# A change to a kernel

A Trainium2 kernel in Tile for eight cores. Each change is traced through the code before it is run; then its result is given, and at the end why.

## The inputs

From the reference program:

~~~python
D_MODEL = 1024
BATCH = 1
SEQ = 512
DEPTH = 1
N_HEADS = 8
HEAD_DIM = 64
N_KV_GROUPS = 2
HEADS_PER_GROUP = N_HEADS // N_KV_GROUPS
ATTN_WIDTH = N_HEADS * HEAD_DIM
KV_WIDTH = N_KV_GROUPS * HEAD_DIM
CMP_BLOCK = 32
CMP_STRIDE = 16
CMP_HIDDEN = 128
SEL_BLOCK = 64
SEL_TOP = 16
WINDOW = 512
Q_CHUNK = 64
FORCE_BONUS = 1.0e4
NEG_INF = -1.0e30
CONV_CH = 512
CONV_WIDTH = 31
FFN_DIM = 2816
FFN_CONV_WIDTH = 3
NORM_EPS = 1e-6
IN_SIZES = (ATTN_WIDTH, KV_WIDTH, KV_WIDTH, KV_WIDTH, KV_WIDTH, KV_WIDTH, KV_WIDTH,
            3 * N_HEADS, 2 * CONV_CH, 2 * D_MODEL)
N_IN = sum(IN_SIZES)
kernel_name = "hybrid_nsa_conformer_convffn"
_drawn_inputs = setup_float32
def setup_float32(seed: int = 0) -> dict:
    key = jax.random.key(0)
    keys = jax.random.split(key, 32)
    counter = [0]
    f32 = jnp.float32
    def nxt():
        k = keys[counter[0]]
        counter[0] += 1
        return k
    def dense(shape, fan_in):
        return jax.random.normal(nxt(), shape, f32) * fan_in ** -0.5
    def gain(shape):
        return 1.0 + 0.05 * jax.random.normal(nxt(), shape, f32)
    def small(shape, scale=0.02):
        return scale * jax.random.normal(nxt(), shape, f32)
    L = DEPTH
    return {
        "x": jax.random.normal(nxt(), (BATCH, SEQ, D_MODEL), f32),
        "norm1_g": gain((L, D_MODEL)),
        "w_in": dense((L, D_MODEL, N_IN), D_MODEL),
        "cmp_pe_k": small((L, CMP_BLOCK, HEAD_DIM), 0.1),
        "cmp_pe_v": small((L, CMP_BLOCK, HEAD_DIM), 0.1),
        "cmp_k_w1": dense((L, CMP_BLOCK * HEAD_DIM, CMP_HIDDEN), CMP_BLOCK * HEAD_DIM),
        "cmp_k_w2": dense((L, CMP_HIDDEN, HEAD_DIM), CMP_HIDDEN),
        "cmp_v_w1": dense((L, CMP_BLOCK * HEAD_DIM, CMP_HIDDEN), CMP_BLOCK * HEAD_DIM),
        "cmp_v_w2": dense((L, CMP_HIDDEN, HEAD_DIM), CMP_HIDDEN),
        "w_attn_br": dense((L, ATTN_WIDTH, D_MODEL), ATTN_WIDTH),
        "conv_dw_w": dense((L, CONV_WIDTH, CONV_CH), CONV_WIDTH),
        "conv_dw_b": small((L, CONV_CH)),
        "conv_ln_g": gain((L, CONV_CH)),
        "conv_ln_b": small((L, CONV_CH)),
        "w_conv_br": dense((L, CONV_CH, D_MODEL), CONV_CH),
        "w_out": dense((L, D_MODEL, D_MODEL), D_MODEL),
        "norm2_g": gain((L, D_MODEL)),
        "ffn_w_up": dense((L, D_MODEL, 2 * FFN_DIM), D_MODEL),
        "ffn_dw_w": dense((L, FFN_CONV_WIDTH, 2 * FFN_DIM), FFN_CONV_WIDTH),
        "ffn_dw_b": small((L, 2 * FFN_DIM)),
        "ffn_w_down": dense((L, FFN_DIM, D_MODEL), FFN_DIM),
        "final_g": gain((D_MODEL,)),
    }
def setup_float32(seed=0):
    import zlib
    import numpy as np
    out = dict(_drawn_inputs(seed))
    spreads = {}
    factors = {'cmp_pe_k': 42.055,
     'cmp_pe_v': 3.037,
     'conv_dw_b': 3.883,
     'conv_ln_g': 2.867,
     'conv_ln_b': 8.0,
     'ffn_dw_b': 4.175,
     'cmp_k_w1': 2.701}
    for name, (base, spread) in spreads.items():
        noise = np.random.default_rng([zlib.crc32(name.encode()), seed]).standard_normal(out[name].shape)
        drawn = base * np.exp(spread * noise) if base else spread * noise
        out[name] = __import__('jax').numpy.asarray(drawn.astype(out[name].dtype))
    for name, factor in factors.items():
        out[name] = (out[name] * factor).astype(out[name].dtype)
    return out
def setup_inputs():
    return {k: jnp.asarray(v).astype(jnp.bfloat16) for k, v in setup_float32(0).items()}
~~~

## The kernel

This version passes the check below. Parts that the changes do not touch are left out, as marked.

~~~python
import numpy as np
import concourse.bass as bass
from concourse import mybir
from concourse.masks import make_identity
BF = mybir.dt.bfloat16
F32 = mybir.dt.float32
ACT = mybir.ActivationFunctionType
ALU = mybir.AluOpType
AX = mybir.AxisListType
GROUPS = [list(range(8))]
EPS = 1e-6
NEG = -1.0e30
def input_shard_spec():
    return {}
def kernel(tc, ins, outs):
    nc = tc.nc
    V, S, P, T = nc.vector, nc.scalar, nc.gpsimd, nc.tensor
    pid = nc.sync.partition_id()
    pidv = nc.vector.partition_id()
    grp = pid // 4
    lq = pid % 4
    x = ins["x"][0]
# ... lines 23 to 25 left out
    SYNC = mybir.DependencyInfo(mybir.DependencyClass.Sync, mybir.DependencyReason.DATA)
    with tc.sbuf_pool(name="c", bufs=1) as cp, tc.sbuf_pool(name="wk", bufs=3) as wk, \
         tc.psum_pool(name="ps", bufs=1) as pp:
        def mm_ps(shape, name, tag="mm", bufs=4):
            return pp.tile(shape, F32, name=name, tag=tag, bufs=bufs)
        def tr_ps(shape, name, dt=BF):
            return pp.tile(shape, dt, name=name, tag="tr", bufs=2)
        def sb(shape, name, dt=BF):
            return cp.tile(shape, dt, name=name)
        def w2k(shape, name, dt=F32):
            return wk.tile(shape, dt, name=name, tag="w2k", bufs=8)
        def ld(out, in_, after=None):
            i = nc.sync.dma_start(out=out, in_=in_)
            if after is not None:
                tc.add_manual_dep(i.ins, after.ins.name, SYNC, reason="keep the DMA queue short")
            return i
        zT = sb([128, 8, 64], "zT")
        oR = sb([128, 8, 64], "oR")
        gR = sb([128, 8, 2, 64], "gR")
# ... lines 45 to 49 left out
        with tc.collective(replica_groups=GROUPS,
                           shared_outs=[zT[0:64], oR[0:64], gR[:], hidR[:], h2T[0][:], h2T[1][:], r2B[:]] + [d[:] for d in dnR] + [fin[:]],
                           sems=12) as cc, tc.manual_schedule():
            sem = list(cc.sems)
            def xchg(dst, src, **kw):
                s = sem.pop(0)
                inc = cc.remote_dma_broadcast_einops(dst, src, remote_sem=s, **kw)
                cc.wait_inc(s, inc, acquire=[dst])
            xr = [wk.tile([128, 1024], BF, name=f"xr{i}", tag="xr", bufs=4) for i in range(4)]
# ... lines 59 to 63 left out
            w_gm = sb([128, 8, 256], "w_gm")
            g8 = sb([8, 128], "g8")
            slope = sb([128, 1], "slope", F32)
# ... lines 67 to 70 left out
            vec = sb([24, 128], "vec")
            fw = sb([8, 352], "fw")
            x_own = sb([64, 1024], "x_own")
            w_cb = sb([128, 4, 1024], "w_cb")
            w_at = sb([128, 4, 1024], "w_at")
            w_ot = sb([128, 8, 1024], "w_ot")
# ... lines 77 to 108 left out
            ld(w_gm[:], w_in[:, :, bass.ds(pid * 256 + 2328, 256)])
            def ld_rows(t, nm, i, after=None):
                ld(t[:, 2 * i:2 * i + 2, :], ins[nm][0].rearrange("(k p) n -> p k n", p=128)[:, 2 * i:2 * i + 2, :], after)
            def ld_up(i, after):
                for av in range(2):
                    ld(w_up[:, 2 * i:2 * i + 2, av, :],
                       ins["ffn_w_up"][0].rearrange("(k p) n -> p k n", p=128)[:, 2 * i:2 * i + 2, bass.ds(pid * 352 + 2816 * av, 352)], after)
# ... lines 116 to 122 left out
            ident = sb([128, 128], "ident")
# ... lines 124 to 138 left out
            po = pp.tile([64, 512], F32, name="ps_o", tag="acc", bufs=1)
# ... lines 140 to 150 left out
            master = sb([128, 512], "master", F32)
            r1 = sb([128, 4], "r1", F32)
            r1h = sb([128, 4], "r1h", F32)
            r1B = sb([128, 512], "r1B", F32)
            psr = pp.tile([128, 512], F32, name="ps_r", tag="u", bufs=1)
            def warm(n):
                for _ in range(n):
                    T.matmul(po[:], lhsT=wz[:, 0:64], rhs=wz[:], start=False, stop=False)
            def xtile(i):
                ps = tr_ps([128, 8, 128], "ps_xt")
                for k in range(8):
                    T.transpose(ps[:, k, :], xr[i][:, 128 * k:128 * k + 128], ident[:])
                V.tensor_tensor(hT[:, :, 128 * i:128 * i + 128], ps[:], g1T[:].unsqueeze(2).broadcast_to([128, 8, 128]), ALU.mult)
            def xscale(i):
                junk = w2k([128, 1024], "junk", BF)
                ss = sb([128, 1], f"ss{i}", F32)
                S.activation(junk[:], xr[i][:], ACT.Square, accum_out=ss[:])
                m = sb([128, 1], f"m1{i}", F32)
                P.tensor_scalar(m[:], ss[:], 1.0 / 1024, EPS, ALU.mult, ALU.add)
                P.tensor_tensor(r1[:, i:i + 1], m[:], nhalf[:, 0:1], ALU.pow)
                d = sb([128, 128], f"d1{i}", F32)
                P.tensor_scalar(d[:], ident[:], r1[:, i:i + 1], None, ALU.mult)
                return d
            def xbcast(i, d):
                T.matmul(psr[:, 128 * i:128 * i + 128], lhsT=ones32[:], rhs=d[:], start=True, stop=True)
            def proj(w, sl):
                n = sl.stop - sl.start
                ps = mm_ps([128, n], "ps_p")
                for k in range(8):
                    T.matmul(ps[:], lhsT=w(k), rhs=hT[:, k, sl], start=(k == 0), stop=(k == 7))
                return ps
            def pv(h):
                ps = mm_ps([128, 2, 131], "ps_v")
                for kt in range(2):
                    for k in range(8):
                        T.matmul(ps[:, kt, :], lhsT=hT[:, k, 256 * h + 128 * kt:256 * h + 128 * kt + 128], rhs=w_v[:, k, :], start=(k == 0), stop=(k == 7))
                for kt in range(2):
                    i = 2 * h + kt
                    S.activation(vR[:, i, :], ps[:, kt, 0:128], ACT.Copy, scale=r1[:, i:i + 1])
                    S.activation(gt[:, i, :], ps[:, kt, 128:131], ACT.Tanh, scale=r1h[:, i:i + 1])
            lc = lambda k: w_c[:, k, :, :].rearrange("p u c -> p (u c)")
            lqq = lambda k: w_q[:, k, :, :].rearrange("p u c -> p (u c)")
            lb = lambda k: w_b[:, k, :, :].rearrange("p u c -> p (u c)")
            lcv = lambda k: w_cv[:, k, :, :].rearrange("p u c -> p (u c)")
            H = [slice(0, 256), slice(256, 512)]
            FULL = slice(0, 512)
# ... lines 197 to 199 left out
            def attn_a(i):
                n = 128 * (i + 1)
                pss = []
                for b in range(2):
                    ps = mm_ps([128, 512], "ps_s")
                    T.matmul(ps[:, 0:n], lhsT=qd[64 * b:64 * b + 64, 128 * i:128 * i + 128], rhs=ksw[64 * b:64 * b + 64, 0:n], start=True, stop=True)
                    pss.append(ps)
                for b in range(2):
                    sneg = w2k([128, 512], "sneg")
                    nmx = wk.tile([128, 1], F32, name="nmx", bufs=8)
                    V.tensor_tensor_reduce(out=sneg[:, 0:n], in0=pss[b][:, 0:n], in1=master[:, 512 - n:512], scale=-1.0, scalar=3.0e38,
                                           op0=ALU.add, op1=ALU.min, accum_out=nmx[:])
                    pr = wk.tile([128, 512], BF, name="pr", bufs=6)
                    S.activation(pr[:, 0:n], sneg[:, 0:n], ACT.Exp, bias=nmx[:], scale=-1.0, accum_out=den[:, i, b:b + 1])
                    prs[i, b] = pr
            def attn_b(i):
                n = 128 * (i + 1)
                V.reciprocal(co[:, i, :], den[:, i, :])
                V.scalar_tensor_tensor(co[:, i, :], gt[:, i, 1:3], 1.0, co[:, i, :], ALU.add, ALU.mult)
                prT = []
                for b in range(2):
                    pq = wk.tile([128, 512], BF, name="pq", bufs=2)
                    V.tensor_scalar(pq[:, 0:n], prs[i, b][:, 0:n], co[:, i, b:b + 1], None, ALU.mult)
                    pst = tr_ps([128, 4, 128], "ps_pt")
                    for kt in range(i + 1):
                        T.transpose(pst[:, kt, :], pq[:, 128 * kt:128 * kt + 128], ident[:])
                    t = wk.tile([128, 4, 128], BF, name="prT", bufs=4)
                    if b == 0:
                        V.tensor_copy(t[:, 0:i + 1, :], pst[:, 0:i + 1, :])
                    else:
                        S.activation(t[:, 0:i + 1, :], pst[:, 0:i + 1, :], ACT.Copy)
                    prT.append(t)
                return prT
            def attn_c(i, prT):
                for b in range(2):
                    for kt in range(i + 1):
                        T.matmul(po[:, 128 * i:128 * i + 128], lhsT=vR[:, kt, 64 * b:64 * b + 64], rhs=prT[b][:, kt, :], start=False, stop=False)
            xtile(0)
            d0 = xscale(0)
            xtile(1)
            d1 = xscale(1)
            warm(1)
            xtile(2)
            d2 = xscale(2)
            S.activation(w_q[:, :, 1, :], w_q[:, :, 0, :], ACT.Copy)
            xbcast(0, d0)
            psc0 = proj(lc, H[0])
            xtile(3)
            xbcast(1, d1)
            S.activation(r1B[:, 0:256], psr[:, 0:256], ACT.Copy)
            d3 = xscale(3)
            V.tensor_tensor(ksw[:, H[0]], psc0[:], r1B[:, H[0]], ALU.mult)
            V.tensor_scalar(master[:], dist[:], slope[:], None, ALU.mult)
            P.affine_select(master[:], master[:], pattern=[[-1, 512]], base=384, channel_multiplier=1, compare_op=ALU.is_ge, fill=NEG)
            psq0 = proj(lqq, H[0])
            V.scalar_tensor_tensor(qd[:, H[0]], psq0[:], 0.125, r1B[:, H[0]], ALU.mult, ALU.mult)
            P.tensor_scalar(r1h[:], r1[:], 0.5, None, ALU.mult)
            P.tensor_copy(cw[:, 64:128], cw[:, 0:64])
            psc1 = proj(lc, H[1])
            attn_a(0)
            xbcast(2, d2)
            xbcast(3, d3)
            S.activation(r1B[:, 256:512], psr[:, 256:512], ACT.Copy)
            V.tensor_tensor(ksw[:, H[1]], psc1[:], r1B[:, H[1]], ALU.mult)
            psq1 = proj(lqq, H[1])
            attn_a(1)
            V.scalar_tensor_tensor(qd[:, H[1]], psq1[:], 0.125, r1B[:, H[1]], ALU.mult, ALU.mult)
            ps = tr_ps([128, 32], "ps_cw")
            T.transpose(ps[:], cw[:], ident[0:32, 0:32])
            cwT = sb([128, 32], "cwT", F32)
            V.tensor_copy(cwT[:], ps[:])
            id2 = sb([128, 64], "id2")
            for hh in range(2):
                P.tensor_scalar(id2[64 * hh:64 * hh + 64, :], ident[64 * hh:64 * hh + 64, 64 * hh:64 * hh + 64], 0.5, None, ALU.mult)
            for hh in range(2):
                n = 16 - hh
                P.tensor_tensor(dg[64 * hh:64 * hh + 64, 0:n, :], id2[64 * hh:64 * hh + 64, :].unsqueeze(1).broadcast_to([64, n, 64]),
                                cwT[64 * hh:64 * hh + 64, hh:31:2].unsqueeze(2).broadcast_to([64, n, 64]), ALU.mult)
            pv(0)
            pscv = proj(lcv, FULL)
            prT0 = attn_b(0)
            ps = tr_ps([128, 8], "ps_pe")
            T.transpose(ps[:], pe8[:], ident[0:8, 0:8])
            peT = sb([128, 8], "peT", F32)
            S.activation(peT[:], ps[:], ACT.Copy)
            prT1 = attn_b(1)
            ag = w2k([128, 512], "ag")
            V.tensor_tensor(ag[:], pscv[:], r1B[:], ALU.mult)
            thc = w2k([64, 512], "thc")
            S.activation(thc[:], ag[64:128, :], ACT.Tanh, scale=0.5)
            attn_a(2)
            V.scalar_tensor_tensor(z2[0:64, 30:542], thc[:], 1.0, ag[0:64, :], ALU.add, ALU.mult)
            V.tensor_copy(z2[64:128, 29:541], z2[0:64, 30:542])
            psb = proj(lb, FULL)
            V.tensor_tensor(kcv[:, 0:512], psb[:], r1B[:], ALU.mult)
            blk = sb([128, 8, 31], "blk")
            V.tensor_tensor(blk[:], kcv[:, bass.ds((pidv % 4) * 8, 496)].rearrange("p (n l) -> p l n", l=16)[:, 0:8, :],
                            peT[:].unsqueeze(2).broadcast_to([128, 8, 31]), ALU.add)
            pv(1)
            attn_c(0, prT0)
            attn_c(1, prT1)
            psh = [tr_ps([128, 31], "ps_h", F32) for i in range(2)]
            for l in range(8):
                for i in range(2):
# ... lines 304 to 306 left out
            hidev = V.tensor_copy(hidO[:, 1, :], psh[1][:])
            xchg(hidR[:], hidO[:].rearrange("p i n -> p (i n)"), repeat="R p n -> S p R n")
            ld_rows(w_ot, "w_out", 0, hidev)
            ld_rows(w_ot, "w_out", 1, hidev)
            attn_a(3)
            psd = mm_ps([128, 256], "ps_dw")
            for i in range(16):
                for h in range(2):
                    T.matmul(psd[64 * h:64 * h + 64, :], lhsT=dg[:, i, :], rhs=z2[:, 256 * h + 2 * i:256 * h + 2 * i + 256], start=(i == 0), stop=(i == 15))
            prT2 = attn_b(2)
            zO = sb([64, 512], "zO")
            for h in range(2):
                zev = S.activation(zO[:, 256 * h:256 * h + 256], psd[64 * h:64 * h + 64, :], ACT.Identity, bias=cwT[64 * h:64 * h + 64, 31:32])
            xchg(zT[0:64], zO[:], rearrange="R p (S f) -> S p R f")
            ld_rows(w_ot, "w_out", 2, zev)
            prT3 = attn_b(3)
            attn_c(2, prT2)
            attn_c(3, prT3)
            psg0 = proj(lambda k: w_gm[:, k, 0:128], FULL)
            distc = sb([128, 4, 31], "distc", F32)
            P.iota(distc[:], [[-128, 4], [16, 31]], base=31, channel_multiplier=-1, allow_small_or_imprecise_dtypes=True)
            mskc = sb([128, 4, 31], "mskc", F32)
            P.tensor_scalar(mskc[:], distc[:], 0.0, NEG, ALU.is_gt, ALU.mult)
            validc = sb([128, 4, 31], "validc", F32)
            P.tensor_scalar(validc[:], distc[:], 0.0, None, ALU.is_le)
            biasc = sb([128, 4, 31], "biasc", F32)
            V.scalar_tensor_tensor(biasc[:], distc[:], slope[:], mskc[:], ALU.mult, ALU.add)
            ps = tr_ps([128, 24], "ps_vec")
            T.transpose(ps[:], vec[:], ident[0:24, 0:24])
            vecT = sb([128, 24], "vecT", F32)
            S.activation(vecT[:], ps[:], ACT.Copy)
            g2T, gfT = vecT[:, 0:8], vecT[:, 8:16]
            lnT = sb([128, 8], "lnT", F32)
            P.tensor_scalar(lnT[:], vecT[:, 16:24], 0.5, None, ALU.mult)
            ps = tr_ps([128, 3, 8], "ps_fw")
            for i in range(3):
                m = 128 if i < 2 else 96
                T.transpose(ps[0:m, i, :], fw[:, 128 * i:128 * i + m], ident[0:8, 0:8])
            fwT = sb([128, 3, 8], "fwT", F32)
            S.activation(fwT[:, 0:2, :], ps[:, 0:2, :], ACT.Copy)
            S.activation(fwT[0:96, 2, :], ps[0:96, 2, :], ACT.Copy)
            fdg = sb([128, 3, 3, 128], "fdg")
            for t in range(3):
                m = 128 if t == 0 else 96
                i, av = (3 + t) // 2, (3 + t) % 2
                P.tensor_tensor(fdg[0:m, t, :, 0:m], ident[0:m, 0:m].unsqueeze(1).broadcast_to([m, 3, m]),
                                fwT[0:m, i, 4 * av:4 * av + 3].unsqueeze(2).broadcast_to([m, 3, m]), ALU.mult)
            hid = sb([128, 62], "hid", F32)
            V.tensor_reduce(hid[:], hidR[:, bass.ds((pidv // 4) * 4, 4), :].rearrange("p r n -> p n r"), AX.X, ALU.add)
            t1 = sb([128, 62], "t1", F32)
            V.tensor_tensor(t1[:], hid[:], hid[:], ALU.mult)
            V.tensor_scalar(t1[:], t1[:], 0.044715, 1.0, ALU.mult, ALU.add)
            V.tensor_tensor(t1[:], t1[:], hid[:], ALU.mult)
            S.activation(t1[:], t1[:], ACT.Tanh, scale=0.7978845608028654)
            ge = sb([128, 2, 31], "ge")
            V.scalar_tensor_tensor(ge[:].rearrange("p i n -> p (i n)"), t1[:], 1.0, hid[:], ALU.add, ALU.mult)
            psk = mm_ps([64, 31], "ps_kc")
            T.matmul(psk[:], lhsT=w2[:, 0, :], rhs=ge[:, 0, :], start=True, stop=True)
            kcT = sb([64, 31], "kcT")
            V.tensor_scalar(kcT[:], psk[:], 0.5, None, ALU.mult)
            psv = mm_ps([31, 64], "ps_vc")
            T.matmul(psv[:], lhsT=ge[:, 1, :], rhs=w2[:, 1, :], start=True, stop=True)
            vc = sb([31, 64], "vc")
            S.activation(vc[:], psv[:], ACT.Copy, scale=0.5)
            pssc = mm_ps([128, 4, 31], "ps_sc")
            for i in range(4):
                T.matmul(pssc[:, i, :], lhsT=qd[0:64, 128 * i:128 * i + 128], rhs=kcT[:], start=True, stop=True)
            V.tensor_copy(zT[64:128, 0:8:2, :], zT[0:64, 1:8:2, :])
            zz = zT[:, 0:8:2, :]
            psm = mm_ps([128, 64], "ps_mu")
            for i in range(4):
                T.matmul(psm[:], lhsT=ones[:], rhs=zT[:, 2 * i, :], start=(i == 0), stop=(i == 3))
            sc = sb([128, 4, 31], "sc", F32)
            V.tensor_tensor(sc[:], pssc[:], biasc[:], ALU.add)
            zc = sb([128, 4, 64], "zc", F32)
            V.scalar_tensor_tensor(zc[:], psm[:].unsqueeze(1).broadcast_to([128, 4, 64]), -1.0 / 512, zz, ALU.mult, ALU.add)
            mc = sb([128, 4], "mc", F32)
            V.tensor_reduce(mc[:], sc[:], AX.X, ALU.max)
            zq = sb([128, 4, 64], "zq")
            S.activation(zq[:], zc[:], ACT.Square)
            V.tensor_tensor(sc[:], sc[:], mc[:].unsqueeze(2).broadcast_to([128, 4, 31]), ALU.subtract)
            S.activation(sc[:], sc[:], ACT.Exp)
            psvr = mm_ps([64, 1], "ps_var")
            for i in range(4):
                T.matmul(psvr[:], lhsT=zq[:, i, :], rhs=ones[:, 0:1], start=(i == 0), stop=(i == 3))
            rv = sb([64, 1], "rv", F32)
            V.tensor_scalar(rv[:], psvr[:], 1.0 / 512, EPS, ALU.mult, ALU.add)
            rvr = sb([64, 1], "rvr", F32)
            P.tensor_tensor(rvr[:], rv[:], nhalf[0:64, 0:1], ALU.pow)
            pc = sb([128, 4, 31], "pc")
            V.tensor_tensor(pc[:], sc[:], validc[:], ALU.mult)
            denc = sb([128, 4], "denc", F32)
            V.tensor_reduce(denc[:], pc[:], AX.X, ALU.add)
            V.tensor_scalar(denc[:], denc[:], 1e-30, None, ALU.max)
            coc = sb([128, 4], "coc", F32)
            V.reciprocal(coc[:], denc[:])
            V.scalar_tensor_tensor(coc[:], gt[:, :, 0], 1.0, coc[:], ALU.add, ALU.mult)
            pcs = sb([128, 4, 31], "pcs")
            V.tensor_tensor(pcs[:], pc[:], coc[:].unsqueeze(2).broadcast_to([128, 4, 31]), ALU.mult)
            psct = tr_ps([31, 4, 128], "ps_ct")
            for i in range(4):
                T.transpose(psct[:, i, :], pcs[:, i, :], ident[:])
            def bcast_rows(r, name):
                d = sb([64, 64], name + "_d", F32)
                V.tensor_scalar(d[:], ident[0:64, 0:64], r, None, ALU.mult)
                pb = mm_ps([128, 64], name + "_ps")
                T.matmul(pb[:], lhsT=ones32[0:64, :], rhs=d[:], start=True, stop=True)
                return pb
            pcT = sb([31, 512], "pcT")
            V.tensor_copy(pcT[:], psct[:].rearrange("p i q -> p (i q)"))
            T.matmul(po[:], lhsT=vc[:], rhs=pcT[:], start=False, stop=True)
            oS = sb([64, 512], "oS")
            pb = bcast_rows(rvr[:], "lnb")
            oev = S.activation(oS[:], po[:], ACT.Copy, scale=0.5)
            xchg(oR[0:64], oS[:], rearrange="R p (S f) -> S p R f")
            ld_rows(w_ot, "w_out", 3, oev)
            for i in range(4):
                ld_up(i, oev)
            psg1 = proj(lambda k: w_gm[:, k, 128:256], FULL)
            V.tensor_tensor(zc[:], zc[:], pb[:].unsqueeze(1).broadcast_to([128, 4, 64]), ALU.mult)
            for i in range(4):
                V.tensor_scalar(zc[:, i, :], zc[:, i, :], lnT[:, i:i + 1], lnT[:, 4 + i:5 + i], ALU.mult, ALU.add)
            tz = sb([128, 4, 64], "tz", F32)
            S.activation(tz[:], zc[:], ACT.Tanh)
            gO = sb([128, 2, 512], "gO")
            gtmp = [w2k([128, 512], f"gtmp{j}") for j in range(2)]
            V.tensor_tensor(gtmp[0][:], psg0[:], r1B[:], ALU.mult)
            S.activation(gO[:, 0, :], gtmp[0][:], ACT.Tanh, scale=0.5)
            zs = sb([128, 4, 64], "zs")
            V.scalar_tensor_tensor(zs[:], tz[:], 1.0, zc[:], ALU.add, ALU.mult)
            V.tensor_tensor(gtmp[1][:], psg1[:], r1B[:], ALU.mult)
            S.activation(gO[:, 1, :], gtmp[1][:], ACT.Tanh, scale=0.5)
            xchg(gR[:], gO[:], rearrange="R p j (S f) -> S p R j f")
            dummy = sb([1, 4], "dummy", F32)
            S.activation(dummy[:], nhalf[0:1, :], ACT.Silu)
            ps = tr_ps([128, 8, 64], "ps_xt2")
            for k in range(8):
                T.transpose(ps[:, k, :], x_own[:, 128 * k:128 * k + 128], ident[0:64, 0:64])
            xT = sb([128, 8, 64], "xT", F32)
            S.activation(xT[:], ps[:], ACT.Copy)
            V.tensor_copy(oR[64:128, 0:8:2, :], oR[0:64, 1:8:2, :])
            gRf = gR[:].rearrange("p r j f -> p (r j) f")
            psyc = mm_ps([128, 8, 64], "ps_yc")
            for n in range(8):
                for i in range(4):
                    T.matmul(psyc[:, n, :], lhsT=w_cb[:, i, 128 * n:128 * n + 128], rhs=zs[:, i, :], start=(i == 0), stop=(i == 3))
            psya = mm_ps([128, 8, 64], "ps_ya")
            mT = sb([128, 8, 64], "mT")
            ma = sb([128, 8, 64], "ma", F32)
            mb = sb([128, 8, 64], "mb", F32)
            V.scalar_tensor_tensor(mb[:], gRf[:, 8:16, :], 1.0, psyc[:], ALU.add, ALU.mult)
            for hf in range(2):
                sl = slice(4 * hf, 4 * hf + 4)
                for n in range(4 * hf, 4 * hf + 4):
                    for i in range(4):
# ... lines 462 to 464 left out
            psw = pp.tile([128, 512], F32, name="ps_warm", tag="u", bufs=1)
            def warm2(n):
                for _ in range(n):
                    T.matmul(psw[:], lhsT=wz[:, 0:128], rhs=wz[:], start=True, stop=True)
# ... lines 469 to 488 left out
            pus = [pp.tile([128, 512], F32, name="ps_u", tag="mm", bufs=4) for t in range(4)] + \
                  [pp.tile([128, 512], F32, name="ps_u4", tag="u", bufs=1), pp.tile([128, 512], F32, name="ps_u5", tag="acc", bufs=1)]
            acts = [sb([128, 512], f"act{i}") for i in range(3)]
            us = {}
            pcs_ = {}
            def up(t, hf):
                i, av = tiles[t]
                m = 128 if i < 2 else 96
                for k in range(4):
                    T.matmul(pus[t][0:m, :], lhsT=w_up[:, 4 * hf + k, av, 128 * i:128 * i + m], rhs=h2T[hf][:, k, :, :].rearrange("p r f -> p (r f)"),
                             start=(hf == 0 and k == 0), stop=(hf == 1 and k == 3))
# ... lines 500 to 510 left out
            V.tensor_copy(r2O[:], pb[:])
            xchg(r2B[:], r2O[:], repeat="R p f -> S p R f")
            r2f = r2B[:].rearrange("p r f -> p (r f)")
            up(2, 0)
            up(3, 0)
            def scale(t):
                m = 128 if t < 4 else 96
                u = wk.tile([128, 512], BF, name="u_ffn", bufs=4)
                V.tensor_tensor(u[0:m, :], pus[t][0:m, :], r2f[0:m, :], ALU.mult)
                us[t] = u
            def conv_pe(t):
                m = 128 if t < 4 else 96
                pc = tr_ps([128, 512], "ps_c3", F32)
                for j in (2, 1, 0):
                    sh = 2 - j
                    T.matmul(pc[0:m, sh:512], lhsT=fdg[0:m, t - 3, j, 0:m], rhs=us[t][0:m, 0:512 - sh], start=(j == 2), stop=(j == 0))
                pcs_[t] = pc
            def conv_dve(t):
                i, av = tiles[t]
                fwc = fwT[:, i, 4 * av:4 * av + 4]
                y = w2k([128, 512], "y_ffn")
                S.activation(y[:], us[t][:], ACT.Identity, bias=fwc[:, 3:4], scale=fwc[:, 2:3])
                V.scalar_tensor_tensor(y[:, 1:], us[t][:, 0:511], fwc[:, 1:2], y[:, 1:], ALU.mult, ALU.add)
                V.scalar_tensor_tensor(y[:, 2:], us[t][:, 0:510], fwc[:, 0:1], y[:, 2:], ALU.mult, ALU.add)
                pcs_[t] = y
            def gate(i):
                m = 128 if i < 2 else 96
                sl = w2k([128, 512], "sl")
                if i < 2:
                    S.activation(sl[:], pcs_[2 * i][:], ACT.Silu)
                else:
                    S.activation(sl[0:m, :], pcs_[4][0:m, :], ACT.Silu, bias=fwT[0:m, 2, 3:4])
                if i < 1:
                    V.tensor_tensor(acts[i][:], sl[:], pcs_[2 * i + 1][:], ALU.mult)
                else:
                    V.scalar_tensor_tensor(acts[i][0:m, :], pcs_[2 * i + 1][0:m, :], fwT[0:m, i, 7:8], sl[0:m, :], ALU.add, ALU.mult)
            up(0, 1)
            scale(0)
            up(1, 1)
            scale(1)
            conv_dve(0)
            up(2, 1)
            scale(2)
            up(3, 1)
            scale(3)
            conv_dve(1)
            up(4, 0)
            up(4, 1)
            conv_pe(3)
            gate(0)
            conv_dve(2)
            scale(4)
            gate(1)
            up(5, 0)
            up(5, 1)
            scale(5)
            def down(pd, n, i):
                m = 128 if i < 2 else 96
                T.matmul(pd[:], lhsT=w_dn[0:m, i, 128 * n:128 * n + 128], rhs=acts[i][0:m, :], start=(i == 0), stop=(i == 2))
            x2 = sb([128, 8, 64], "x2", F32)
            x2g = sb([128, 8, 64], "x2g")
            sq3 = sb([128, 8, 64], "sq3")
            dnO = [wk.tile([128, 2, 512], BF, name=f"dnO{i}", tag="xr", bufs=4) for i in range(4)]
            pds = [mm_ps([128, 512], "ps_d") for n in range(4)] + [pp.tile([128, 512], F32, name="ps_d4", tag="u", bufs=1)]
            for n in range(3):
                down(pds[n], n, 0)
            conv_pe(4)
            for n in range(3, 5):
                down(pds[n], n, 0)
            conv_pe(5)
            gate(2)
            pds.append(pp.tile([128, 512], F32, name="ps_d5", tag="acc", bufs=1))
            down(pds[5], 5, 0)
# ... lines 584 to 625 left out
~~~

## The check

Each version is built for the chip and then run in the instruction-level simulator with its race detector on. The run must end, and the outputs must be finite and agree with the reference within bounds. A version can fail by a data race, a semaphore race, a deadlock, NaN or inf, wrong values, a read of memory that it has not written, or a refusal by the build. The simulator fills memory that was never written with NaN and refuses most reads of bytes that still belong to an earlier tile. Tile gives a tile its slot at its first write; tiles of one tag take their slots in the order in which the code first writes them, while other ready work may be reordered; a deadlock over slots is found when the kernel is built. The race detector takes semaphore waits and drains, with what follows from them, as order. Queue order serves between TensorE's matmuls and transposes, except in the row-tile case below; on another engine it does not order a compute instruction's write after an earlier compute instruction's read, whatever the distance. It also counts as data races, when nothing orders them, two engines on one PSUM bank and 32-partition quadrant, reads included; two matmuls from different row tiles of one tiling mode into one bank and quadrant; and two Pool instructions in which different Q7 cores both read or both write the same 16 partitions, the cores being counted from each operand's start partition. A wait on an engine's compute instruction covers its earlier compute instructions. Most reads of SBUF or PSUM bytes last written under another tensor's name are refused, padding included.

## Change 1, to the kernel above

~~~diff
--- before.py
+++ after.py
@@ -173,14 +173,14 @@
                 return d
             def xbcast(i, d):
                 T.matmul(psr[:, 128 * i:128 * i + 128], lhsT=ones32[:], rhs=d[:], start=True, stop=True)
-            def proj(w, sl):
+            def proj(w, sl, tag="mm", bufs=4):
                 n = sl.stop - sl.start
-                ps = mm_ps([128, n], "ps_p")
+                ps = mm_ps([128, n], "ps_p", tag, bufs)
                 for k in range(8):
                     T.matmul(ps[:], lhsT=w(k), rhs=hT[:, k, sl], start=(k == 0), stop=(k == 7))
                 return ps
-            def pv(h):
-                ps = mm_ps([128, 2, 131], "ps_v")
+            def pv(h, tag="mm"):
+                ps = mm_ps([128, 2, 131], "ps_v", tag, 1 if tag == "u" else 4)
                 for kt in range(2):
                     for k in range(8):
                         T.matmul(ps[:, kt, :], lhsT=hT[:, k, 256 * h + 128 * kt:256 * h + 128 * kt + 128], rhs=w_v[:, k, :], start=(k == 0), stop=(k == 7))
@@ -242,24 +242,24 @@
             xtile(2)
             d2 = xscale(2)
             S.activation(w_q[:, :, 1, :], w_q[:, :, 0, :], ACT.Copy)
+            V.tensor_scalar(master[:], dist[:], slope[:], None, ALU.mult)
+            P.affine_select(master[:], master[:], pattern=[[-1, 512]], base=384, channel_multiplier=1, compare_op=ALU.is_ge, fill=NEG)
             xbcast(0, d0)
             psc0 = proj(lc, H[0])
             xtile(3)
+            d3 = xscale(3)
             xbcast(1, d1)
             S.activation(r1B[:, 0:256], psr[:, 0:256], ACT.Copy)
-            d3 = xscale(3)
             V.tensor_tensor(ksw[:, H[0]], psc0[:], r1B[:, H[0]], ALU.mult)
-            V.tensor_scalar(master[:], dist[:], slope[:], None, ALU.mult)
-            P.affine_select(master[:], master[:], pattern=[[-1, 512]], base=384, channel_multiplier=1, compare_op=ALU.is_ge, fill=NEG)
             psq0 = proj(lqq, H[0])
             V.scalar_tensor_tensor(qd[:, H[0]], psq0[:], 0.125, r1B[:, H[0]], ALU.mult, ALU.mult)
             P.tensor_scalar(r1h[:], r1[:], 0.5, None, ALU.mult)
             P.tensor_copy(cw[:, 64:128], cw[:, 0:64])
             psc1 = proj(lc, H[1])
-            attn_a(0)
             xbcast(2, d2)
             xbcast(3, d3)
             S.activation(r1B[:, 256:512], psr[:, 256:512], ACT.Copy)
+            attn_a(0)
             V.tensor_tensor(ksw[:, H[1]], psc1[:], r1B[:, H[1]], ALU.mult)
             psq1 = proj(lqq, H[1])
             attn_a(1)
@@ -268,6 +268,8 @@
             T.transpose(ps[:], cw[:], ident[0:32, 0:32])
             cwT = sb([128, 32], "cwT", F32)
             V.tensor_copy(cwT[:], ps[:])
+            pv(0, "u")
+            pscv = proj(lcv, FULL)
             id2 = sb([128, 64], "id2")
             for hh in range(2):
                 P.tensor_scalar(id2[64 * hh:64 * hh + 64, :], ident[64 * hh:64 * hh + 64, 64 * hh:64 * hh + 64], 0.5, None, ALU.mult)
@@ -275,29 +277,26 @@
                 n = 16 - hh
                 P.tensor_tensor(dg[64 * hh:64 * hh + 64, 0:n, :], id2[64 * hh:64 * hh + 64, :].unsqueeze(1).broadcast_to([64, n, 64]),
                                 cwT[64 * hh:64 * hh + 64, hh:31:2].unsqueeze(2).broadcast_to([64, n, 64]), ALU.mult)
-            pv(0)
-            pscv = proj(lcv, FULL)
-            prT0 = attn_b(0)
             ps = tr_ps([128, 8], "ps_pe")
             T.transpose(ps[:], pe8[:], ident[0:8, 0:8])
             peT = sb([128, 8], "peT", F32)
             S.activation(peT[:], ps[:], ACT.Copy)
-            prT1 = attn_b(1)
+            prT0 = attn_b(0)
             ag = w2k([128, 512], "ag")
             V.tensor_tensor(ag[:], pscv[:], r1B[:], ALU.mult)
             thc = w2k([64, 512], "thc")
             S.activation(thc[:], ag[64:128, :], ACT.Tanh, scale=0.5)
             attn_a(2)
+            psb = proj(lb, FULL, "u", 1)
             V.scalar_tensor_tensor(z2[0:64, 30:542], thc[:], 1.0, ag[0:64, :], ALU.add, ALU.mult)
             V.tensor_copy(z2[64:128, 29:541], z2[0:64, 30:542])
-            psb = proj(lb, FULL)
+            prT1 = attn_b(1)
             V.tensor_tensor(kcv[:, 0:512], psb[:], r1B[:], ALU.mult)
             blk = sb([128, 8, 31], "blk")
             V.tensor_tensor(blk[:], kcv[:, bass.ds((pidv % 4) * 8, 496)].rearrange("p (n l) -> p l n", l=16)[:, 0:8, :],
                             peT[:].unsqueeze(2).broadcast_to([128, 8, 31]), ALU.add)
+            attn_a(3)
             pv(1)
-            attn_c(0, prT0)
-            attn_c(1, prT1)
             psh = [tr_ps([128, 31], "ps_h", F32) for i in range(2)]
             for l in range(8):
                 for i in range(2):
@@ -308,49 +307,25 @@
             xchg(hidR[:], hidO[:].rearrange("p i n -> p (i n)"), repeat="R p n -> S p R n")
             ld_rows(w_ot, "w_out", 0, hidev)
             ld_rows(w_ot, "w_out", 1, hidev)
-            attn_a(3)
             psd = mm_ps([128, 256], "ps_dw")
             for i in range(16):
                 for h in range(2):
                     T.matmul(psd[64 * h:64 * h + 64, :], lhsT=dg[:, i, :], rhs=z2[:, 256 * h + 2 * i:256 * h + 2 * i + 256], start=(i == 0), stop=(i == 15))
-            prT2 = attn_b(2)
             zO = sb([64, 512], "zO")
-            for h in range(2):
-                zev = S.activation(zO[:, 256 * h:256 * h + 256], psd[64 * h:64 * h + 64, :], ACT.Identity, bias=cwT[64 * h:64 * h + 64, 31:32])
+            S.activation(zO[:, 0:256], psd[0:64, :], ACT.Identity, bias=cwT[0:64, 31:32])
+            zev = V.tensor_scalar(zO[:, 256:512], psd[64:128, :], cwT[64:128, 31:32], None, ALU.add)
             xchg(zT[0:64], zO[:], rearrange="R p (S f) -> S p R f")
             ld_rows(w_ot, "w_out", 2, zev)
-            prT3 = attn_b(3)
-            attn_c(2, prT2)
-            attn_c(3, prT3)
-            psg0 = proj(lambda k: w_gm[:, k, 0:128], FULL)
+            prT2 = attn_b(2)
+            attn_c(0, prT0)
+            attn_c(1, prT1)
+            psg0 = proj(lambda k: w_gm[:, k, 0:128], FULL, "u", 1)
             distc = sb([128, 4, 31], "distc", F32)
             P.iota(distc[:], [[-128, 4], [16, 31]], base=31, channel_multiplier=-1, allow_small_or_imprecise_dtypes=True)
             mskc = sb([128, 4, 31], "mskc", F32)
             P.tensor_scalar(mskc[:], distc[:], 0.0, NEG, ALU.is_gt, ALU.mult)
             validc = sb([128, 4, 31], "validc", F32)
             P.tensor_scalar(validc[:], distc[:], 0.0, None, ALU.is_le)
-            biasc = sb([128, 4, 31], "biasc", F32)
-            V.scalar_tensor_tensor(biasc[:], distc[:], slope[:], mskc[:], ALU.mult, ALU.add)
-            ps = tr_ps([128, 24], "ps_vec")
-            T.transpose(ps[:], vec[:], ident[0:24, 0:24])
-            vecT = sb([128, 24], "vecT", F32)
-            S.activation(vecT[:], ps[:], ACT.Copy)
-            g2T, gfT = vecT[:, 0:8], vecT[:, 8:16]
-            lnT = sb([128, 8], "lnT", F32)
-            P.tensor_scalar(lnT[:], vecT[:, 16:24], 0.5, None, ALU.mult)
-            ps = tr_ps([128, 3, 8], "ps_fw")
-            for i in range(3):
-                m = 128 if i < 2 else 96
-                T.transpose(ps[0:m, i, :], fw[:, 128 * i:128 * i + m], ident[0:8, 0:8])
-            fwT = sb([128, 3, 8], "fwT", F32)
-            S.activation(fwT[:, 0:2, :], ps[:, 0:2, :], ACT.Copy)
-            S.activation(fwT[0:96, 2, :], ps[0:96, 2, :], ACT.Copy)
-            fdg = sb([128, 3, 3, 128], "fdg")
-            for t in range(3):
-                m = 128 if t == 0 else 96
-                i, av = (3 + t) // 2, (3 + t) % 2
-                P.tensor_tensor(fdg[0:m, t, :, 0:m], ident[0:m, 0:m].unsqueeze(1).broadcast_to([m, 3, m]),
-                                fwT[0:m, i, 4 * av:4 * av + 3].unsqueeze(2).broadcast_to([m, 3, m]), ALU.mult)
             hid = sb([128, 62], "hid", F32)
             V.tensor_reduce(hid[:], hidR[:, bass.ds((pidv // 4) * 4, 4), :].rearrange("p r n -> p n r"), AX.X, ALU.add)
             t1 = sb([128, 62], "t1", F32)
@@ -358,8 +333,12 @@
             V.tensor_scalar(t1[:], t1[:], 0.044715, 1.0, ALU.mult, ALU.add)
             V.tensor_tensor(t1[:], t1[:], hid[:], ALU.mult)
             S.activation(t1[:], t1[:], ACT.Tanh, scale=0.7978845608028654)
+            prT3 = attn_b(3)
+            biasc = sb([128, 4, 31], "biasc", F32)
+            V.scalar_tensor_tensor(biasc[:], distc[:], slope[:], mskc[:], ALU.mult, ALU.add)
             ge = sb([128, 2, 31], "ge")
             V.scalar_tensor_tensor(ge[:].rearrange("p i n -> p (i n)"), t1[:], 1.0, hid[:], ALU.add, ALU.mult)
+            attn_c(2, prT2)
             psk = mm_ps([64, 31], "ps_kc")
             T.matmul(psk[:], lhsT=w2[:, 0, :], rhs=ge[:, 0, :], start=True, stop=True)
             kcT = sb([64, 31], "kcT")
@@ -368,35 +347,41 @@
             T.matmul(psv[:], lhsT=ge[:, 1, :], rhs=w2[:, 1, :], start=True, stop=True)
             vc = sb([31, 64], "vc")
             S.activation(vc[:], psv[:], ACT.Copy, scale=0.5)
+            V.tensor_copy(zT[64:128, 0:8:2, :], zT[0:64, 1:8:2, :])
+            zz = zT[:, 0:8:2, :]
             pssc = mm_ps([128, 4, 31], "ps_sc")
             for i in range(4):
                 T.matmul(pssc[:, i, :], lhsT=qd[0:64, 128 * i:128 * i + 128], rhs=kcT[:], start=True, stop=True)
-            V.tensor_copy(zT[64:128, 0:8:2, :], zT[0:64, 1:8:2, :])
-            zz = zT[:, 0:8:2, :]
             psm = mm_ps([128, 64], "ps_mu")
             for i in range(4):
                 T.matmul(psm[:], lhsT=ones[:], rhs=zT[:, 2 * i, :], start=(i == 0), stop=(i == 3))
+            attn_c(3, prT3)
             sc = sb([128, 4, 31], "sc", F32)
             V.tensor_tensor(sc[:], pssc[:], biasc[:], ALU.add)
             zc = sb([128, 4, 64], "zc", F32)
             V.scalar_tensor_tensor(zc[:], psm[:].unsqueeze(1).broadcast_to([128, 4, 64]), -1.0 / 512, zz, ALU.mult, ALU.add)
+            psg1 = proj(lambda k: w_gm[:, k, 128:256], FULL)
             mc = sb([128, 4], "mc", F32)
             V.tensor_reduce(mc[:], sc[:], AX.X, ALU.max)
             zq = sb([128, 4, 64], "zq")
             S.activation(zq[:], zc[:], ACT.Square)
             V.tensor_tensor(sc[:], sc[:], mc[:].unsqueeze(2).broadcast_to([128, 4, 31]), ALU.subtract)
             S.activation(sc[:], sc[:], ACT.Exp)
+            gO = sb([128, 2, 512], "gO")
+            gtmp = [w2k([128, 512], f"gtmp{j}") for j in range(2)]
+            V.tensor_tensor(gtmp[0][:], psg0[:], r1B[:], ALU.mult)
+            S.activation(gO[:, 0, :], gtmp[0][:], ACT.Tanh, scale=0.5)
             psvr = mm_ps([64, 1], "ps_var")
             for i in range(4):
                 T.matmul(psvr[:], lhsT=zq[:, i, :], rhs=ones[:, 0:1], start=(i == 0), stop=(i == 3))
+            pc = sb([128, 4, 31], "pc")
+            V.tensor_tensor(pc[:], sc[:], validc[:], ALU.mult)
+            denc = sb([128, 4], "denc", F32)
+            V.tensor_reduce(denc[:], pc[:], AX.X, ALU.add)
             rv = sb([64, 1], "rv", F32)
             V.tensor_scalar(rv[:], psvr[:], 1.0 / 512, EPS, ALU.mult, ALU.add)
             rvr = sb([64, 1], "rvr", F32)
             P.tensor_tensor(rvr[:], rv[:], nhalf[0:64, 0:1], ALU.pow)
-            pc = sb([128, 4, 31], "pc")
-            V.tensor_tensor(pc[:], sc[:], validc[:], ALU.mult)
-            denc = sb([128, 4], "denc", F32)
-            V.tensor_reduce(denc[:], pc[:], AX.X, ALU.add)
             V.tensor_scalar(denc[:], denc[:], 1e-30, None, ALU.max)
             coc = sb([128, 4], "coc", F32)
             V.reciprocal(coc[:], denc[:])
@@ -417,33 +402,47 @@
             T.matmul(po[:], lhsT=vc[:], rhs=pcT[:], start=False, stop=True)
             oS = sb([64, 512], "oS")
             pb = bcast_rows(rvr[:], "lnb")
-            oev = S.activation(oS[:], po[:], ACT.Copy, scale=0.5)
+            S.activation(oS[:, 0:256], po[:, 0:256], ACT.Copy, scale=0.5)
+            oev = V.tensor_scalar(oS[:, 256:512], po[:, 256:512], 0.5, None, ALU.mult)
             xchg(oR[0:64], oS[:], rearrange="R p (S f) -> S p R f")
-            ld_rows(w_ot, "w_out", 3, oev)
+            V.tensor_tensor(gtmp[1][:], psg1[:], r1B[:], ALU.mult)
+            gev = S.activation(gO[:, 1, :], gtmp[1][:], ACT.Tanh, scale=0.5)
+            xchg(gR[:], gO[:], rearrange="R p j (S f) -> S p R j f")
+            ld_rows(w_ot, "w_out", 3, gev)
             for i in range(4):
-                ld_up(i, oev)
-            psg1 = proj(lambda k: w_gm[:, k, 128:256], FULL)
+                ld_up(i, gev)
+            ps = tr_ps([128, 24], "ps_vec")
+            T.transpose(ps[:], vec[:], ident[0:24, 0:24])
+            vecT = sb([128, 24], "vecT", F32)
+            V.tensor_copy(vecT[:], ps[:])
+            g2T, gfT = vecT[:, 0:8], vecT[:, 8:16]
+            lnT = sb([128, 8], "lnT", F32)
+            V.tensor_scalar(lnT[:], vecT[:, 16:24], 0.5, None, ALU.mult)
+            ps = tr_ps([128, 8, 64], "ps_xt2")
+            for k in range(8):
+                T.transpose(ps[:, k, :], x_own[:, 128 * k:128 * k + 128], ident[0:64, 0:64])
+            xT = sb([128, 8, 64], "xT", F32)
+            S.activation(xT[:], ps[:], ACT.Copy)
             V.tensor_tensor(zc[:], zc[:], pb[:].unsqueeze(1).broadcast_to([128, 4, 64]), ALU.mult)
             for i in range(4):
                 V.tensor_scalar(zc[:, i, :], zc[:, i, :], lnT[:, i:i + 1], lnT[:, 4 + i:5 + i], ALU.mult, ALU.add)
             tz = sb([128, 4, 64], "tz", F32)
             S.activation(tz[:], zc[:], ACT.Tanh)
-            gO = sb([128, 2, 512], "gO")
-            gtmp = [w2k([128, 512], f"gtmp{j}") for j in range(2)]
-            V.tensor_tensor(gtmp[0][:], psg0[:], r1B[:], ALU.mult)
-            S.activation(gO[:, 0, :], gtmp[0][:], ACT.Tanh, scale=0.5)
             zs = sb([128, 4, 64], "zs")
             V.scalar_tensor_tensor(zs[:], tz[:], 1.0, zc[:], ALU.add, ALU.mult)
-            V.tensor_tensor(gtmp[1][:], psg1[:], r1B[:], ALU.mult)
-            S.activation(gO[:, 1, :], gtmp[1][:], ACT.Tanh, scale=0.5)
-            xchg(gR[:], gO[:], rearrange="R p j (S f) -> S p R j f")
             dummy = sb([1, 4], "dummy", F32)
             S.activation(dummy[:], nhalf[0:1, :], ACT.Silu)
-            ps = tr_ps([128, 8, 64], "ps_xt2")
-            for k in range(8):
-                T.transpose(ps[:, k, :], x_own[:, 128 * k:128 * k + 128], ident[0:64, 0:64])
-            xT = sb([128, 8, 64], "xT", F32)
-            S.activation(xT[:], ps[:], ACT.Copy)
+            ps = tr_ps([128, 3, 8], "ps_fw")
+            for i in range(3):
+                m = 128 if i < 2 else 96
+                T.transpose(ps[0:m, i, :], fw[:, 128 * i:128 * i + m], ident[0:8, 0:8])
+            fwT = sb([128, 3, 8], "fwT", F32)
+            S.activation(fwT[:, 0:2, :], ps[:, 0:2, :], ACT.Copy)
+            S.activation(fwT[0:96, 2, :], ps[0:96, 2, :], ACT.Copy)
+            fdg = sb([128, 2, 3, 96], "fdg")
+            for av in range(2):
+                P.tensor_tensor(fdg[0:96, av, :, :], ident[0:96, 0:96].unsqueeze(1).broadcast_to([96, 3, 96]),
+                                fwT[0:96, 2, 4 * av:4 * av + 3].unsqueeze(2).broadcast_to([96, 3, 96]), ALU.mult)
             V.tensor_copy(oR[64:128, 0:8:2, :], oR[0:64, 1:8:2, :])
             gRf = gR[:].rearrange("p r j f -> p (r j) f")
             psyc = mm_ps([128, 8, 64], "ps_yc")
@@ -519,11 +518,10 @@
                 V.tensor_tensor(u[0:m, :], pus[t][0:m, :], r2f[0:m, :], ALU.mult)
                 us[t] = u
             def conv_pe(t):
-                m = 128 if t < 4 else 96
                 pc = tr_ps([128, 512], "ps_c3", F32)
                 for j in (2, 1, 0):
                     sh = 2 - j
-                    T.matmul(pc[0:m, sh:512], lhsT=fdg[0:m, t - 3, j, 0:m], rhs=us[t][0:m, 0:512 - sh], start=(j == 2), stop=(j == 0))
+                    T.matmul(pc[0:96, sh:512], lhsT=fdg[0:96, t - 4, j, :], rhs=us[t][0:96, 0:512 - sh], start=(j == 2), stop=(j == 0))
                 pcs_[t] = pc
             def conv_dve(t):
                 i, av = tiles[t]
@@ -540,7 +538,7 @@
                     S.activation(sl[:], pcs_[2 * i][:], ACT.Silu)
                 else:
                     S.activation(sl[0:m, :], pcs_[4][0:m, :], ACT.Silu, bias=fwT[0:m, 2, 3:4])
-                if i < 1:
+                if i < 2:
                     V.tensor_tensor(acts[i][:], sl[:], pcs_[2 * i + 1][:], ALU.mult)
                 else:
                     V.scalar_tensor_tensor(acts[i][0:m, :], pcs_[2 * i + 1][0:m, :], fwT[0:m, i, 7:8], sl[0:m, :], ALU.add, ALU.mult)
@@ -556,14 +554,14 @@
             conv_dve(1)
             up(4, 0)
             up(4, 1)
-            conv_pe(3)
+            conv_dve(2)
             gate(0)
-            conv_dve(2)
             scale(4)
-            gate(1)
             up(5, 0)
             up(5, 1)
+            conv_dve(3)
             scale(5)
+            gate(1)
             def down(pd, n, i):
                 m = 128 if i < 2 else 96
                 T.matmul(pd[:], lhsT=w_dn[0:m, i, 128 * n:128 * n + 128], rhs=acts[i][0:m, :], start=(i == 0), stop=(i == 2))
~~~

### Trace

1. The diff, hunk by hunk.
- `proj` and `pv` take a tag, so PSUM tag "u" (1 bank) can serve them besides "mm" (4 banks).
- `master` work moves ahead of `xbcast(0, d0)`. `xscale(3)` moves up and `attn_a(0)` moves after the second `r1B` copy.
- `pv(0, "u")` and `pscv` (mm) move before the `id2`/`dg` work. `psb` goes to "u", `attn_b(1)` comes later and `attn_a(3)` comes before `pv(1)`.
- `attn_c(0)` and `attn_c(1)` leave their place before `psh` and now stand after `attn_b(2)`. This touches tag "prT" (bufs 4), tag "tr" (2 banks) and `po`.
- `zO` is written half by ScalarE and half by VectorE. `psg0` goes to "u".
- `vecT`, `lnT`, `fwT` and `fdg` move down, and `fdg` shrinks to [128, 2, 3, 96].
- `attn_b(3)`, `attn_c(2)`, `attn_c(3)`, `psg1` and the `gO` work are interleaved with the compressed branch.
- `oS` is evacuated by two engines. The `gR` exchange is earlier, and the loads hang on `gev`.
- `conv_pe` serves only t = 4 and 5. `conv_dve(3)` is added, and `gate(1)` takes the plain product.

2. Tag "u". The order is `psr`, `ps_v`, `psb`, `psg0`, then `ps_warm`. `psr` is last read by `S.activation(r1B[:, 256:512], ...)`, before `pv(0, "u")`. `ps_v` is read by the `vR`/`gt` activations inside `pv`. `psb` is read by `V.tensor_tensor(kcv...)`, before `psg0`, and `psg0` by `gtmp[0]`, before `psw`. Every release stands earlier in the code than the next first write.

3. Tag "mm", 4 slots, numbered by first write: 1 psc0, 2 psq0, 3 psc1, 4-5 attn_a(0), 6 psq1, 7-8 attn_a(1), 9 pscv, 10-11 attn_a(2), 12-13 attn_a(3), 14 pv(1), 15 psd, 16 psk, 17 psv, 18 pssc, 19 psm, 20 psg1, 21 psvr, 22 lnb_ps, 23 psyc, 24 psya.
- First trip: tile 5 needs psc0, read by `ksw[:, H[0]]` before `attn_a(0)`.
- Middle: tile 13 needs pscv, read by `ag` before `attn_a(3)`.
- Last: tile 24 needs psg1, read by `gtmp[1]` long before. Tile 23 needs psm, read by `zc`.
No mm slot waits on later code.

4. Tag "pr", bufs 6. `attn_a(3)` writes the 7th and 8th tiles, which need `prs[0, 0]` and `prs[0, 1]`. `attn_b(0)` reads both in its `pq` lines, and `attn_b(0)` now precedes `attn_a(3)`. Closed.

5. Tag "prT": `t = wk.tile([128, 4, 128], BF, name="prT", bufs=4)`. `attn_b(0)` takes tiles 1-2 and `attn_b(1)` takes tiles 3-4. Their only readers are `attn_c(0, prT0)` and `attn_c(1, prT1)`. Before the change both stood ahead of `attn_b(2)`. Now the code reads `prT2 = attn_b(2)`, `attn_c(0, prT0)`, `attn_c(1, prT1)`. Tile 5 is therefore first written by `attn_b(2)`, b = 0, while all four slots are held by tiles whose readers come later. Can the engines still pass through this order?

6. `attn_b(2)` per queue, i = 2, n = 384.
- VectorE: reciprocal; `co`; `pq` b0; `V.tensor_copy(t[:, 0:3, :], ...)` b0; `pq` b1.
- TensorE: three transposes b0; three transposes b1; then `attn_c(0)`: matmul b0, matmul b1; then `attn_c(1)`.
- ScalarE: the `t` copy b1.
The transposes b0 run, since `psh` has been evacuated and a "tr" slot is free. VectorE then reaches the copy into prT tile 5. It needs tile 1 released, which means the `attn_c(0)` b0 matmul done. That matmul stands behind the transposes b1 on TensorE. They read `pq` b1, which VectorE writes only after the held copy. The cycle is V copy b0, then T `attn_c(0)`, then T transposes b1, then V `pq` b1, then V copy b0.

7. Could spare buffers break the cycle? `pq` has bufs 2 and "tr" has 2, but neither changes where `pq` b1 stands behind the copy on VectorE. If VectorE did not block there, both "tr" banks could be filled and TensorE could go on to `attn_c(0)`. In code order the b0 copy comes first, so it blocks.

8. Could the scheduler hoist `attn_c(0)`? Its operands `vR` and prT tile 1 are ready, so a reordering scheduler could issue it before the transposes b1. The region is opened with `tc.manual_schedule()`, whose name and the hand-interleaved code point to keeping the written order. In written order the copy's slot is not released by anything earlier, so the build finds the cycle. How far manual scheduling pins the order is not printed, and this is the remaining doubt.

9. `attn_b(3)` takes tiles 7-8, needing tiles 3-4, released by `attn_c(1)`, which precedes it. Only `attn_b(2)` is caught.

10. `zO` and `oS`. `V.tensor_scalar(zO[:, 256:512], psd[64:128, :], cwT[64:128, 31:32], ...)` reads quadrants 2-3 of psd, while ScalarE reads quadrants 0-1. For `oS` both engines read `po` partitions 0-63 in one bank. The Trainium skill's PSUM page counts that as a collision if simultaneous, reads included. The tile-level bank tracking serialises two engines on one bank, so the pair is ordered. The two operands of each are legal: one PSUM tensor, SBUF output.

11. Accumulation in `po`: all `attn_c` matmuls are `start=False` and still stand before the `vc` matmul. The closing groups between them and the `vc` matmul lie in other banks, so `po`'s written bits are not cleared by them.

12. FFN. `conv_dve(3)` adds the bias through `fwc[:, 3:4]`, so `gate(1)` rightly drops `fwT[..., 7:8]`. `fdg` index `t - 4` is 0 and 1, and tiles 4 and 5 both have i = 2, matching `fwT[0:96, 2, 4 * av:...]`. `u_ffn` bufs 4: `scale(4)` needs `us[0]`, read by `conv_dve(0)`, and `scale(5)` needs `us[1]`, read by `conv_dve(1)`. `gate(0)` finds `pcs_[0]` and `pcs_[1]` present. Values hold.

13. Exchanges. `sem.pop(0)` is still called in one order on every core: hidR, zT, oR, gR. `vecT` is written before `lnT` reads it, `lnT` before `zc` reads it, and `fwT` before `fdg`. `dist` and `slope` are filled in left-out lines, and the moved `master` read is tracked as a dependency.

14. Weighing: the one fault met is the 5th prT tile against 4 slots, with its releasing matmuls placed behind transposes that depend on the blocked VectorE queue. In written order it occurs on every run and precedes anything numeric. The forecast is a deadlock over slots found at the build, with doubt only in whether ready work is hoisted.

Verdict before the run: it deadlocks (chance of passing: 14 in 100).

### Result

The version deadlocked.

~~~text
concourse.bass_interp.DeadlockException: Deadlock detected!
Tile prT_595 (needed by I-596, InstTensorCopy from kernel.py::228) is waiting for a slot of tag 'prT' (without tag= or offset=, a tile's tag is its name) of pool 'wk' (bufs=4); all of that tag's slots are held by prT_432, prT_438, prT_476, prT_483.
If the tiles on a line above must be live at the same time, raise bufs= for their tag or give some of them another tag.
Core 0, ins I-598, InstTensorScalarPtr from kernel.py::222 deadlocked waiting for instruction I-596, InstTensorCopy from kernel.py::228 to start in instruction I-598
Core 0, ins I-600, InstMatmult from kernel.py::225 deadlocked waiting for instruction I-598, InstTensorScalarPtr from kernel.py::222 to complete in instruction I-600
Core 0, ins I-601, InstMatmult from kernel.py::225 deadlocked waiting for instruction I-598, InstTensorScalarPtr from kernel.py::222 to complete in instruction I-601
Core 0, ins I-601, InstMatmult from kernel.py::225 deadlocked waiting for instruction I-600, InstMatmult from kernel.py::225 to start in instruction I-601
Core 0, ins I-602, InstMatmult from kernel.py::225 deadlocked waiting for instruction I-601, InstMatmult from kernel.py::225 to start in instruction I-602
Core 0, ins I-604, InstActivation from kernel.py::230 deadlocked waiting for instruction I-602, InstMatmult from kernel.py::225 to complete in instruction I-604
Core 0, ins I-604, InstActivation from kernel.py::230 deadlocked waiting for instruction I-601, InstMatmult from kernel.py::225 to complete in instruction I-604
Core 0, ins I-604, InstActivation from kernel.py::230 deadlocked waiting for instruction I-600, Ins
~~~

## Trying a fix

Steps 5 and 6 found it: prT_595, wanted by copy I-596, is tile 5; prT_432, prT_438, prT_476 and prT_483 are tiles 1-4. I-598 is `pq` b1, and I-600 to I-602 its transposes. `attn_c(0, prT0)` must precede `attn_b(2)`; that needs no extra SBUF.

~~~diff
--- before.py
+++ after.py
@@ -317,6 +317,6 @@
             xchg(zT[0:64], zO[:], rearrange="R p (S f) -> S p R f")
             ld_rows(w_ot, "w_out", 2, zev)
+            attn_c(0, prT0)
             prT2 = attn_b(2)
-            attn_c(0, prT0)
             attn_c(1, prT1)
             psg0 = proj(lambda k: w_gm[:, k, 0:128], FULL, "u", 1)
~~~

The two matmuls of `attn_c(0)` now free tiles 1 and 2 before `attn_b(2)` writes tiles 5 and 6. `attn_c(1)` frees 3 and 4 before `attn_b(3)` writes 7 and 8. Their operands are ready by then, and `po` still accumulates before its closing `vc` matmul. No space is added. The remaining risk is a second fault in the large reordering or in the left-out lines; the slot counts for "mm", "u", "tr", "pr" and "w2k" close. Chance of passing: 85 in 100.

The patched version passed the check.

The run confirms that the patch cures the slot deadlock for the check; the patched version was not run on a chip. It gives up one part of the change: `attn_c(0)` no longer follows `attn_b(2)` on TensorE. "must precede" is too strong: the message itself also offers to "raise bufs=". That the counts for "mm", "u", "tr" and "w2k" close rests partly on left-out lines. No other printed place needs mending.

## Why change 1 failed

A tile waits at its first write until a slot of its tag is released; this comes from the check's slot rule and the message. Before the change, `attn_c(0, prT0)` and `attn_c(1, prT1)` stood ahead of `prT2 = attn_b(2)`, so all four slots had been released, in written order, before the fifth tile needed one.

On a chip. The build stops while the instructions are being ordered, so no program exists and nothing reaches a chip.

The trace in hindsight. The forecast was right. Steps 5 and 6 decided it, and the message confirms the link through the b = 1 `pq`.

The result settles step 8's doubt: the `attn_c(0)` matmuls were not hoisted ahead of the transposes.

Step 6's free "tr" slot rests partly on the left-out `psh` lines. Step 1 names tag "tr" for the move of `attn_c`, but `attn_c` takes no "tr" tile: it reads "prT" tiles and writes `po`. Step 2's list ends at `ps_warm`, before `ps_u4` and `ps_d4`. Step 3's count ends at `ps_ya`, before the left-out lines and the later `ps_u` and `ps_d` tiles. Step 12's indices rest partly on the left-out `tiles` table. Step 13 leans on unseen lines for `dist` and `slope`. No second fault was reported, and the patched version passed.

To carry over. When calls that release a pool tag's tiles are moved behind the call that takes the next ones, count the live tiles against `bufs`. Then check whether, in written order under `tc.manual_schedule()`, the releasing instructions stand behind work that waits for the blocked write, or for an instruction queued behind it.
